# A change to a kernel

A Trainium2 kernel in raw Bass. Each change is traced through the code before it is run; then its result is given, and at the end why.

## The inputs

From the reference program:

~~~python
D_MODEL = 1024
BATCH = 1
SEQ = 256
DEPTH = 2
D_MIX = D_MODEL
D_MLSTM = D_MIX // 2
D_SB = D_MIX - D_MLSTM
H_MLSTM = 4
DH_MLSTM = D_MLSTM // H_MLSTM
H_SB = 8
DH_SB = D_SB // H_SB
CONV_K = 4
MLSTM_CHUNK = 64
SB_BLOCK = 128
P_IN = 4 * D_MLSTM + 2 * H_MLSTM + 3 * D_SB
D_FF_DENSE = 2752
N_EXPERTS = 8
TOP_K = 2
D_FF_EXPERT = 3584
N_DENSE_LAYERS = (DEPTH + 1) // 2
N_MOE_LAYERS = DEPTH // 2
EPS = 1e-6
M_INIT = -1e30
kernel_name = 'hybrid_mlstm_stickbreak_moe'
_drawn_inputs = setup_inputs
def setup_inputs(seed: int = 0) -> dict:
    key = jax.random.key(seed)
    ks = jax.random.split(key, 20)
    f32 = jnp.float32
    nrm = lambda k, shape, fan_in: jax.random.normal(k, shape, f32) * (fan_in ** -0.5)
    return {
        'x': jax.random.normal(ks[0], (BATCH, SEQ, D_MODEL), f32),
        'norm_mix_g': 1.0 + 0.02 * jax.random.normal(ks[1], (DEPTH, D_MODEL), f32),
        'w_in': nrm(ks[2], (DEPTH, D_MODEL, P_IN), D_MODEL),
        'b_igate': 0.1 * jax.random.normal(ks[3], (DEPTH, H_MLSTM), f32),
        'b_fgate': 3.0 + 3.0 * jax.random.uniform(ks[4], (DEPTH, H_MLSTM), f32),
        'conv_w': nrm(ks[5], (DEPTH, CONV_K, 2 * D_MLSTM), CONV_K),
        'conv_b': 0.02 * jax.random.normal(ks[6], (DEPTH, 2 * D_MLSTM), f32),
        'g_mlstm': 1.0 + 0.02 * jax.random.normal(ks[7], (DEPTH, D_MLSTM), f32),
        'g_sb': 1.0 + 0.02 * jax.random.normal(ks[8], (DEPTH, D_SB), f32),
        'w_out': nrm(ks[9], (DEPTH, D_MIX, D_MODEL), D_MIX),
        'norm_ffn_g': 1.0 + 0.02 * jax.random.normal(ks[10], (DEPTH, D_MODEL), f32),
        'ffn_w_gate': nrm(ks[11], (N_DENSE_LAYERS, D_MODEL, D_FF_DENSE), D_MODEL),
        'ffn_w_up': nrm(ks[12], (N_DENSE_LAYERS, D_MODEL, D_FF_DENSE), D_MODEL),
        'ffn_w_down': nrm(ks[13], (N_DENSE_LAYERS, D_FF_DENSE, D_MODEL), D_FF_DENSE),
        'w_router': nrm(ks[14], (N_MOE_LAYERS, D_MODEL, N_EXPERTS), D_MODEL),
        'moe_w_gate': nrm(ks[15], (N_MOE_LAYERS, N_EXPERTS, D_MODEL, D_FF_EXPERT), D_MODEL),
        'moe_w_up': nrm(ks[16], (N_MOE_LAYERS, N_EXPERTS, D_MODEL, D_FF_EXPERT), D_MODEL),
        'moe_w_down': nrm(ks[17], (N_MOE_LAYERS, N_EXPERTS, D_FF_EXPERT, D_MODEL), D_FF_EXPERT),
        'norm_final_g': 1.0 + 0.02 * jax.random.normal(ks[18], (D_MODEL,), f32),
    }
def setup_inputs(seed=0):
    import zlib
    import numpy as np
    out = dict(_drawn_inputs(seed))
    spreads = {}
    factors = {'b_igate': 38.205,
     'conv_b': 3.439,
     'g_mlstm': 2.902,
     'norm_final_g': 8.381,
     'g_sb': 3.972,
     'norm_ffn_g': 3.289}
    for name, (base, spread) in spreads.items():
        noise = np.random.default_rng([zlib.crc32(name.encode()), seed]).standard_normal(out[name].shape)
        drawn = base * np.exp(spread * noise) if base else spread * noise
        out[name] = __import__('jax').numpy.asarray(drawn.astype(out[name].dtype))
    for name, factor in factors.items():
        out[name] = (out[name] * factor).astype(out[name].dtype)
    return out
~~~

## The kernel

This version passes the check below. Parts that the changes do not touch are left out, as marked.

~~~python
from contextlib import ExitStack
import concourse.bass as bass
from concourse import mybir
F32 = mybir.dt.float32
F32R = mybir.dt.float32r
BF16 = mybir.dt.bfloat16
I32 = mybir.dt.int32
U32 = mybir.dt.uint32
ALU = mybir.AluOpType
ACT = mybir.ActivationFunctionType
AX = mybir.AxisListType
P = 128
TT = 2
D = 1024
KC = D // P
# ... lines 16 to 23 left out
F_DENSE = 2752
F_EXPERT = 3584
E = 8
FB = 512
NEG = -1e30
EPS = 1e-6
NRAW = 6
NSPLIT = 3
PIECE = 2048
QS, KS, VS, QM, KM, VM, OM = range(7)
BLOCKS = 7
FIRST_COLUMN = [SBC, SBC + 512, SBC + 1024, 0, DM, 2 * DM, 3 * DM]
OUT_PIECES = (2, 3, 0, 1)
MIX_PIECES = 2 * BLOCKS + 4
DENSE_FULL = F_DENSE // FB
TAIL = F_DENSE - DENSE_FULL * FB
FFN_PIECES = 6 * DENSE_FULL + 3
EB = F_EXPERT // FB
JOB_PIECES = 6 * EB
MIX_BASE = [0, MIX_PIECES + FFN_PIECES]
FFN_BASE = MIX_PIECES
# ... lines 45 to 52 left out
def gate_piece(f, half):
    return half if f == 0 else 4 + 6 * (f - 1) + half
def down_piece(f, half, blocks):
    return 8 + 6 * f + half if f < blocks - 1 else 6 * blocks - 2 + half
class Loop:
    def __init__(self):
        self.reg, self.per = None, {}
    def at(self, kind, value):
        return value if self.reg is None else self.reg * self.per[kind] + value
DUMP = E * P
def trunk(nc, x, w_in, b_igate, b_fgate, conv_w, conv_b, g_mlstm, g_sb, w_out,
# ... lines 64 to 68 left out
    with ExitStack() as ctx:
        def sb(name, shape, dt=F32):
            return ctx.enter_context(nc.sbuf_tensor(name, shape, dt))
        def sem(name):
            return ctx.enter_context(nc.semaphore(name))
        raw = sb("raw", [P, NRAW, PIECE])
        whi = sb("whi", [P, NSPLIT, PIECE], F32R)
        wlo = sb("wlo", [P, NSPLIT, PIECE], F32R)
# ... lines 77 to 79 left out
        xT_hi = sb("xT_hi", [P, KC, TT * P], F32R)
        xT_lo = sb("xT_lo", [P, KC, TT * P], F32R)
        with nc.sbuf_tensor("shift", [P, HM, 384], F32) as shift:
            pass
        hid_hi = sb("hid_hi", [P, 2, 1024], F32R)
        hid_lo = sb("hid_lo", [P, 2, 1024], F32R)
# ... lines 86 to 89 left out
        more = sb("more", [P, 1664])
# ... lines 91 to 97 left out
        ident = sb("ident", [P, P])
        ident_b = sb("ident_b", [P, P], BF16)
        zero_b = sb("zero_b", [P, P], BF16)
# ... lines 101 to 123 left out
        rstd = sb("rstd", [P, 2])
# ... lines 125 to 139 left out
        ps = ctx.enter_context(nc.psum_tensor("ps", [P, 8, 512], F32))
# ... lines 141 to 151 left out
        silu = scratch[:, 0:1024]
        prod = scratch[:, 1024:2048]
# ... lines 154 to 162 left out
        def token_scale(v):
            return rb[:].rearrange("p (o t) -> p o t", o=1).to_broadcast([P, v, TT * P])
# ... lines 165 to 175 left out
        arrived = [sem(f"arrived{i}") for i in range(NRAW)]
        hi_ready = sem("hi_ready")
        lo_ready = sem("lo_ready")
        piece_used = sem("piece_used")
# ... lines 180 to 190 left out
        gT_in = sem("gT_in")
        hT_ps = sem("hT_ps")
        hT_hi_ready = sem("hT_hi_ready")
        hT_ready = sem("hT_ready")
# ... lines 195 to 202 stand in the diff
        gain_in = [sem("gain_in0"), sem("gain_in1")]
        eps_ready = sem("eps_ready")
        consts = sem("consts")
# ... lines 206 to 215 left out
        rstd_ready = sem("rstd_ready")
# ... lines 217 to 256 left out
        sil_ready = sem("sil_ready")
        prod_ready = sem("prod_ready")
        hid_hi_ready = sem("hid_hi_ready")
        hid_ready = sem("hid_ready")
# ... lines 261 to 301 left out
        block = ctx.enter_context(nc.Block())
        Y_ROUTE, Y_FINAL = 8, 10
        MIX_SEAM, FFN_SEAM, ROUTE_SEAM = (0, 2), 1, 3
        PER_JOB = {"piece": JOB_PIECES, "block": EB, "job": 1, "tile": TT, "half": 2, "stored": 16,
                   "part": 2 * TT}
        @block.sync
        def _(sp):
            loop = Loop()
            def load(i, parts):
                if loop.reg is not None or i >= NRAW:
                    sp.wait_ge(lo_ready, loop.at("piece", i - NRAW + 1))
                for place, src in parts:
                    sp.dma_start(place, src).then_inc(arrived[i % NRAW], 16)
# ... lines 315 to 337 left out
            def first_rows_of(i, part, to):
                sp.dma_start(raw[:, i, PIECE // 2 * part:PIECE // 2 * (part + 1)]
# ... lines 340 to 342 left out
                             .rearrange("(k p) n -> p k n", p=P)).then_inc(to, 16)
# ... lines 344 to 352 left out
            wg, wu, wd = ffn_w_gate[0], ffn_w_up[0], ffn_w_down[0]
            for half in range(2):
                cols(n + half, wg, half, 0)
            for half in range(2):
                cols(n + 2 + half, wu, half, 0)
            with sp.Fori(0, DENSE_FULL - 1) as r:
                loop.reg, loop.per = r, {"piece": 6}
                for half in range(2):
                    cols(n + 4 + half, wg, half, (r + 1) * FB)
                for half in range(2):
                    cols(n + 6 + half, wu, half, (r + 1) * FB)
                for half in range(2):
                    two_rows(n + 8 + half, wd, r * FB + 256 * half)
# ... lines 366 to 374 stand in the diff
                n += 1
            v = raw[:, n % NRAW, :].rearrange("p (k n) -> p k n", k=2)
            load(n, [(v[:, 0], wd[c0:c0 + P, :]), (v[:, 1], wd[F_DENSE - P:, :])])
            mixer(1)
            def job(e, next_rows=False):
# ... lines 380 to 382 left out
                for f in range(EB):
                    for w, o in ((moe_w_gate, 0), (moe_w_up, 2)):
                        for half in range(2):
                            cols(n + gate_piece(f, half) + o, expert(w), half, f * FB)
# ... lines 387 to 411 left out
            for t in range(TT):
                for c in range(2):
# ... lines 414 to 417 left out
                    cs = slice(512 * c, 512 * c + 512)
                    sp.dma_start(out[0, t * P:(t + 1) * P, cs], y[:, t, cs]).then_inc(stored, 16)
            sp.wait_ge(stored, 16 * 2 * TT)
        @block.gpsimd
        def _(pool):
# ... lines 423 to 426 left out
            pool.memset(zero_b[:], 0.0).then_inc(zero_ready, 1)
# ... lines 428 to 588 left out
        def _(act):
            loop = Loop()
            done = [0]
# ... lines 592 to 596 left out
            def split(i):
                act.wait_ge(arrived[i % NRAW], arrival(i, loop))
                if loop.reg is not None or i >= NSPLIT:
                    act.wait_ge(piece_used, loop.at("piece", i - NSPLIT + 1))
                act.activation(whi[:, i % NSPLIT, :], raw[:, i % NRAW, :], ACT.Copy
                               ).then_inc(hi_ready, 1)
            def split_upto(i):
                while done[0] <= i:
                    split(done[0])
                    done[0] += 1
            def tables(name):
                act.preload_act_table_set(name)
            def square(u, m):
# ... lines 610 to 619 left out
                cs = slice(512 * c, 512 * c + 512)
# ... lines 621 to 630 left out
            def hT_copy(s, half, to, upto=KC):
                act.wait_ge(hT_ps, 4 * (s - 1) + 2 * half + TT)
                for c in range(min(4, upto - 4 * half)):
                    k = 4 * half + c
                    if s == FFN_SEAM and k == 2 * OUT_PIECES[3]:
                        act.wait_ge(piece_used, MIX_BASE[0] + MIX_PIECES)
# ... lines 637 to 643 stand in the diff
                    act.wait_ge(xT_ps, 2 * q + t + 1)
                    act.activation(xT_hi[:, 4 * half:4 * half + 4, t * P:(t + 1) * P],
                                   ps[:, bank + t, :].rearrange("p (c t) -> p c t", t=P), ACT.Copy
                                   ).then_inc(xT_hi_ready, 1)
            def seam(s):
                square(s, 0)
                square(s, 1)
                hT_copy(s, 0, xT_hi)
# ... lines 652 to 656 left out
            def mixer(l):
                n, q, s = MIX_BASE[l], 2 * l, MIX_SEAM[l]
                if l == 0:
                    def xT_high(k0, k1):
                        for k in range(k0, k1):
                            act.activation(xT_hi[:, k, :], xT_f[:, k, :], ACT.Copy,
                                           scale=gT[:, s, k:k + 1]).then_inc(hT_hi_ready, 1)
                    def high_part(i, c0, c1, ready):
                        act.activation(whi[:, i, c0:c1], raw[:, i, c0:c1], ACT.Copy).then_inc(ready, 1)
# ... lines 666 to 685 left out
                    act.activation(wif_hi[:], wif[:], ACT.Copy).then_inc(wif_hi_ready, 1)
# ... lines 687 to 765 left out
                for b in range(BLOCKS):
                    for half in range(2):
# ... lines 768 to 785 left out
                        if i == 11:
                            tables("silu_and_others")
                            for g in range(2):
                                act.wait_ge(conv_done, 4 * l + 2 * g + 2)
                                act.activation(qkc[:, 4 * g:4 * g + 4, :], qkc[:, 4 * g:4 * g + 4, :],
                                               ACT.Silu).then_inc(silu_done, 1)
# ... lines 792 to 812 left out
                split_upto(n + 2 * BLOCKS + 3)
                xT_copy_half(q + 1, 0, 0)
                split_upto(n + 2 * BLOCKS + 4)
                split_upto(n + 2 * BLOCKS + 5)
# ... lines 817 to 819 left out
            tables("sqrt_and_others")
            act.wait_ge(eps_ready, 1)
            mixer(0)
# ... lines 823 to 862 stand in the diff
            square(s, 1)
            hT_copy(s, 0, xT_f)
            square(s, 2)
# ... lines 866 to 869 left out
            split_upto(MOE_BASE + 2)
# ... lines 871 to 875 left out
            def gathered(o):
                for half in range(2):
                    act.wait_ge(xg_ps, loop.at("half", 2 * o + half + 1))
                    act.activation(xT_hi[:, 4 * half:4 * half + 4, 0:P],
                                   ps[:, 2 + half, :].rearrange("p (c t) -> p c t", t=P),
                                   ACT.Copy).then_inc(xg_hi_ready, 1)
            def scatter_matrix():
                act.wait_ge(scatT_ps, loop.at("job", 2 - E))
                act.activation(scatT[:], ps[:, 6, 0:256].rearrange("p (t c) -> p t c", t=TT),
                               ACT.Copy).then_inc(scatT_ready, 1)
            def e_silu(i, f):
                act.wait_ge(piece_used, loop.at("piece", n + i + 1))
                act.activation(silu[:, 0:512], ps[:, 2 * (f % 2), :], ACT.Silu).then_inc(e_sil, 1)
            def hid_high(f):
                act.wait_ge(e_hidT, loop.at("block", f + 1))
                if f >= 2:
                    act.wait_ge(piece_used, loop.at("piece", n + down_piece(f - 2, 1, EB) + 1))
                act.activation(hid_hi[:, f % 2, 0:512], ps[:, 4 + f % 2, :], ACT.Copy
                               ).then_inc(e_hid_hi, 1)
            def rest_of_job(then_next):
                for i in range(4, JOB_PIECES + (4 if then_next else 0)):
# ... lines 897 to 902 left out
                    for f in range(1, EB):
                        if i == gate_piece(f, 1):
                            hid_high(f - 1)
                            act.wait_ge(e_prod, loop.at("block", f))
# ... lines 907 to 909 left out
                    if i == JOB_PIECES - 1:
                        for c in range(2):
                            if c == 0:
                                act.wait_ge(o_sum, loop.at("job", 1))
                            else:
                                act.wait_ge(piece_used, loop.at("piece", n + JOB_PIECES))
# ... lines 916 to 968 left out
        def _(dve):
            loop = Loop()
            done = [0]
# ... lines 972 to 981 left out
            def split(i):
                dve.wait_ge(hi_ready, loop.at("piece", i + 1))
                dve.tensor_tensor(wlo[:, i % NSPLIT, :], raw[:, i % NRAW, :],
                                  whi[:, i % NSPLIT, :].bitcast(F32), ALU.subtract).then_inc(lo_ready, 1)
            def split_upto(i):
                while done[0] <= i:
                    split(done[0])
                    done[0] += 1
            gains_in = {1: 32, 4: 32, 5: 48, 6: 48}
            def norm_rows():
                dve.wait_ge(gain_in[0], gains_in[6])
                for t in range(TT):
                    dve.wait_ge(rms_ready, TT * 4 + t + 1)
                    dve.reciprocal(rstd[:, t:t + 1], rms[:, t:t + 1]).then_inc(rstd_ready, 1)
                    dve.wait_ge(rstd_ready, 4 + t + 1)
                    for c in range(2):
                        cs = slice(512 * c, 512 * c + 512)
# ... lines 999 to 1001 left out
            def reciprocals(s):
                dve.wait_ge(rms_ready, TT * (s + 1))
                dve.reciprocal(rstd[:], rms[:]).then_inc(rstd_ready, 1)
                dve.wait_ge(rstd_ready, s + 1)
            def token_diagonal(s):
                reciprocals(s)
                for t in range(TT):
                    dve.tensor_scalar(diag[:, t, :], ident[:], rstd[:, t:t + 1], None, ALU.mult
                                      ).then_inc(diag_ready, 1)
            def hT_rest(s, half):
                for c in range(4):
# ... lines 1013 to 1015 left out
                    dve.scalar_tensor_tensor(xT_lo[:, k, :], turned(s, half, c), gT[:, s, k:k + 1],
                                             xT_hi[:, k, :].bitcast(F32), ALU.mult, ALU.subtract
                                             ).then_inc(hT_ready, 1)
            def seam(s, used, first_piece):
# ... lines 1020 to 1026 stand in the diff
                    dve.wait_ge(xT_hi_ready, 2 * q + t + 1)
                    v = slice(4 * half, 4 * half + 4), slice(t * P, (t + 1) * P)
                    dve.tensor_tensor(xT_lo[:, v[0], v[1]],
                                      ps[:, bank + t, :].rearrange("p (c t) -> p c t", t=P),
                                      xT_hi[:, v[0], v[1]].bitcast(F32), ALU.subtract
                                      ).then_inc(xT_ready, 1)
# ... lines 1033 to 1039 stand in the diff
                    def xT_low(k0, k1):
                        for k in range(k0, k1):
                            dve.wait_ge(hT_hi_ready, k + 1)
                            dve.scalar_tensor_tensor(xT_lo[:, k, :], xT_f[:, k, :], gT[:, s, k:k + 1],
                                                     xT_hi[:, k, :].bitcast(F32), ALU.mult,
                                                     ALU.subtract).then_inc(hT_ready, 1)
                    def low_part(i, c0, c1, ready):
                        dve.tensor_tensor(wlo[:, i, c0:c1], raw[:, i, c0:c1],
                                          whi[:, i, c0:c1].bitcast(F32), ALU.subtract
# ... lines 1049 to 1065 left out
                    done[0] = 2
                    split_upto(n + 2)
                    dve.wait_ge(wif_hi_ready, 1)
                    dve.tensor_tensor(wif_lo[:], wif[:], wif_hi[:].bitcast(F32), ALU.subtract
                                      ).then_inc(wif_ready, 1)
                    dve.wait_ge(ident_ready, 1)
                    token_diagonal(s)
                    dve.wait_ge(consts, CONSTS)
                else:
# ... lines 1075 to 1081 stand in the diff
                        ins = dve.scalar_tensor_tensor(qsT[:], bank, DHS ** -0.5, token_scale(4),
                                                       ALU.mult, ALU.mult)
                    else:
                        g = b - QM
                        to = ksT[:] if b == KS else qkp[:, 4 * g:4 * g + 4, 3:259]
                        ins = dve.tensor_tensor(to, bank, token_scale(4), ALU.mult)
                    ins.then_inc(cols_out, 1)
                def convolve(g, part):
# ... lines 1090 to 1228 left out
            def add_row(used, s, m):
                if m < 3:
                    dve.wait_ge(sums_out, 3 * (s - 1) + m + 1)
                else:
                    dve.wait_ge(piece_used, used)
                c, t = m // TT, m % TT
                part = h[:, t, 512 * c:512 * c + 512]
                dve.tensor_tensor(part, part, ps[:, 4 + 2 * t + c, :], ALU.add).then_inc(h_ready, 1)
            def add_rows(used, s):
                for m in range(4):
                    if m == 3:
                        hT_rest(s, 0)
# ... lines 1241 to 1295 stand in the diff
                if part == 0:
                    dve.wait_ge(hi_ready, i + 1)
                c = slice(PIECE // 2 * part, PIECE // 2 * (part + 1))
                ins = dve.tensor_tensor(wlo[:, i % NSPLIT, c], raw[:, i % NRAW, c],
                                        whi[:, i % NSPLIT, c].bitcast(F32), ALU.subtract)
                if part == 0:
# ... lines 1302 to 1312 left out
            for k in range(ROUTE_ACT, KC):
                dve.tensor_scalar(xT_f[:, k, :], turned(s, 1, k - 4), gT[:, s, k:k + 1], None, ALU.mult
                                  ).then_inc(hT_ready, 1)
# ... lines 1316 to 1474 left out
        def _(pe):
            loop = Loop()
            def passes(acc, x_hi, x_lo, w_hi, w_lo, start, stop, weights_move):
                for m, (a, b) in enumerate(((x_hi, w_hi), (x_lo, w_hi), (x_hi, w_lo))):
                    lhs, rhs = (a, b) if weights_move else (b, a)
                    ins = pe.matmul(acc, lhs, rhs, start=start and m == 0, stop=stop and m == 2,
                                    skip_group_check=True)
                return ins
            def piece(i, k):
                pe.wait_ge(lo_ready, loop.at("piece", i + 1))
                return (whi[:, i % NSPLIT, :].rearrange("p (k n) -> p k n", k=k),
                        wlo[:, i % NSPLIT, :].rearrange("p (k n) -> p k n", k=k))
            def keep_busy(n, bank):
                for _ in range(n):
                    pe.matmul(ps[:, bank, 0:P], zero_b[:], zero_b[:], start=True, stop=True,
                              skip_group_check=True)
            def transpose_y(tiles, half, t, bank):
                pe.wait_ge(y_ready, tiles + t + 1)
                for c in range(4):
                    c0 = 512 * half + c * P
# ... lines 1495 to 1497 left out
            def transpose_h(s, half, t):
                pe.wait_ge(h_ready, 4 * (s - 1) + 2 * half + t + 1)
                if half == 1 and s < ROUTE_SEAM:
                    pe.wait_ge(hT_ready, 8 * s + 4)
                for c in range(4):
                    c0 = 512 * half + c * P
                    ins = pe.transpose(turned(s, half, c)[:, t * P:(t + 1) * P], h[:, t, c0:c0 + P],
                                       ident[:])
                ins.then_inc(hT_ps, 1)
            def first_columns_out(i, half, s):
                if i > 1:
                    pe.wait_ge(lo_ready, i + 1)
                hi, lo = (v[:, i % NSPLIT, :].rearrange("p (k n) -> p k n", k=4) for v in (whi, wlo))
                for two in range(2):
                    both = (2 * two, 2 * two + 1)
                    order = [(c, k) for c in range(4) for k in both]
                    if i == 0:
                        order = [(c, k) for k in both for c in range(4)]
                    if i == 1:
                        pe.wait_ge((second_lo, lo_ready)[two], (1, 2)[two])
                    for c, k in order:
                        acc = ps[:, c // 2, 256 * (c % 2):256 * (c % 2) + 256]
                        kk = 4 * half + k
                        if c == 0:
                            pe.wait_ge(hT_ready, 8 * s + kk + 1)
                            if i == 0:
                                pe.wait_ge(*((first_lo, k + 1) if k < 3 else (lo_ready, 1)))
                        ins = passes(acc, xT_hi[:, kk, :], xT_lo[:, kk, :],
                                     hi[:, k, c * P:(c + 1) * P], lo[:, k, c * P:(c + 1) * P],
                                     start=half == 0 and k == 0 and c % 2 == 0,
                                     stop=half == 1 and k == 3, weights_move=False)
                    if half == 0 and two == 0 and s:
                        for t in range(TT):
                            transpose_h(s, 1, t)
                ins.then_inc(piece_used, 1)
# ... lines 1533 to 1539 stand in the diff
                ins.then_inc(rb_ps, 1)
            def pair_sums(l, p):
                if p == 3:
                    pe.wait_ge(softp_ready, 4 * l + p + 1)
# ... lines 1544 to 1548 left out
                for a in range(2):
                    z = ps[:, 4 + a, :]
                    if p == 3:
                        later, all_ = tri_neg[:].bitcast(F32), neg1[:].bitcast(F32)
                        pe.matmul(z[:, 0:256], later, softp[:, a, 0:256], start=False, stop=False,
                                  skip_group_check=True)
                        pe.matmul(z[:, P:256], all_, softp[:, a, 256:384], start=False, stop=True,
                                  skip_group_check=True)
                        ins = pe.matmul(z[:, 256:384], later, softp[:, a, 256:384], start=False,
                                        stop=True, skip_group_check=True)
                    else:
                        for part, v in enumerate((soft_hi, soft_lo)):
                            pe.matmul(z[:, 0:384], tri_neg[:], v[:, a, :], start=False, stop=False,
                                      skip_group_check=True)
# ... lines 1563 to 1565 left out
            def columns_out(i, half, bank, between=None):
                hi, lo = piece(i, 4)
                for c in range(4):
                    acc = ps[:, bank + c // 2, 256 * (c % 2):256 * (c % 2) + 256]
                    for k in range(4):
                        kk = 4 * half + k
                        ins = passes(acc, xT_hi[:, kk, :], xT_lo[:, kk, :],
                                     hi[:, k, c * P:(c + 1) * P], lo[:, k, c * P:(c + 1) * P],
                                     start=half == 0 and k == 0 and c % 2 == 0,
                                     stop=half == 1 and k == 3, weights_move=False)
                    if c == 1 and between is not None:
                        pair_sums(*between)
                ins.then_inc(piece_used, 1)
            def tokens_out(i, half, bank, between=None):
                hi, lo = piece(i, 4)
                for t in range(TT):
                    s = slice(t * P, (t + 1) * P)
                    for k in range(4):
                        kk = 4 * half + k
                        ins = passes(ps[:, bank + t, :], xT_hi[:, kk, s], xT_lo[:, kk, s],
                                     hi[:, k, :], lo[:, k, :], start=half == 0 and k == 0,
                                     stop=half == 1 and k == 3, weights_move=True)
                    if t == 0 and between is not None:
                        pair_sums(*between)
                ins.then_inc(piece_used, 1)
            def two_rows_out(i, hi_of, lo_of, first, last, chunks=(0, 1), tiles=(0, 1), seam=None):
                hi, lo = piece(i, 2)
                order = [(t, c) for t in tiles for c in range(2)]
                if last:
                    order = [(t, c) for c in range(2) for t in tiles]
                for m, (t, c) in enumerate(order):
                    s = slice(c * 512, (c + 1) * 512)
                    for kk in chunks:
                        ins = passes(ps[:, 4 + 2 * t + c, :], hi_of(kk, t), lo_of(kk, t),
                                     hi[:, kk, s], lo[:, kk, s], start=first and kk == 0,
                                     stop=last and kk == 1, weights_move=True)
                    if last and m < 3:
                        ins.then_inc(sums_out, 1)
                    if last and m in (1, 2):
                        transpose_h(seam, 0, m - 1)
                if 1 in chunks and 1 in tiles:
                    ins.then_inc(piece_used, 1)
            def mixer(l):
# ... lines 1609 to 1667 left out
                def pair_values(p):
# ... lines 1669 to 1673 left out
                    for a in range(2):
# ... lines 1675 to 1678 left out
                        pe.matmul(ps[:, 7, o1], aT[:, a, P:256], vs[:, 0, s], start=True, stop=False,
                                  skip_group_check=True)
# ... lines 1681 to 1714 left out
                def out_rows(i, chunks=(0, 1), tiles=(0, 1)):
                    c0 = 2 * OUT_PIECES[i]
                    two_rows_out(n + 2 * BLOCKS + i,
                                 lambda kk, t: xT_hi[:, c0 + kk, t * P:(t + 1) * P],
                                 lambda kk, t: xT_lo[:, c0 + kk, t * P:(t + 1) * P],
                                 first=i == 0, last=i == 3, chunks=chunks, tiles=tiles, seam=s + 1)
# ... lines 1721 to 1738 left out
                out_rows(3)
            pe.wait_ge(zero_ready, 1)
            keep_busy(BEFORE_X, 6)
# ... lines 1742 to 1808 stand in the diff
                if m in (1, 2):
                    transpose_h(MIX_SEAM[1], 0, m - 1)
            ins.then_inc(piece_used, 1)
            mixer(1)
            s = ROUTE_SEAM
            def logits(k):
                if k < ROUTE_ACT:
                    pe.wait_ge(hT_hi_ready, 8 * s + k + 1)
                else:
                    pe.wait_ge(hT_ready, 8 * s + k - ROUTE_ACT + 1)
                for t in range(TT):
                    ins = pe.matmul(ps[:, 4 + 2 * t, 0:WIDE], xT_f[:, k, t * P:(t + 1) * P],
                                    wr[:, E * k:E * k + WIDE], start=k == 0, stop=k == KC - 1,
                                    skip_group_check=True)
# ... lines 1823 to 1831 left out
            logits(KC - 1).then_inc(route_ps, 1)
# ... lines 1833 to 1836 left out
            pe.matmul(ps[:, 5, 8:16], ones_b[:], ch[:, 0], start=True, stop=False,
                      skip_group_check=True)
            pe.matmul(ps[:, 5, 8:16], tri[:], ch[:, 1], start=False, stop=True, skip_group_check=True)
            for t in range(TT):
                ins = pe.matmul(ps[:, 5, 16:24], ones_b[:], ch[:, t], start=t == 0, stop=t == 1,
                                skip_group_check=True)
# ... lines 1843 to 1845 left out
            def gather(o, first=False):
                if o:
                    pe.wait_ge(x_slots_in, loop.at("stored", 16))
                else:
                    pe.wait_ge(slots_ready, TT if loop.reg is None else loop.at("tile", 6 - 2 * E))
                for c in range(KC):
# ... lines 1852 to 1854 left out
                    to = first_rows(c) if first else ps[:, 2 + c // 4, P * (c % 4):P * (c % 4) + P]
# ... lines 1856 to 1907 left out
            def scatter():
                for c in range(2):
                    pe.wait_ge(o_ready, loop.at("half", c + 3 - 2 * E))
                    for t in range(TT):
                        bank = ps[:, 2 + 2 * t + c, :]
                        pe.matmul(bank, scatT[:, t, :], o_hi[:, c, :], start=True, stop=False,
                                  skip_group_check=True)
# ... lines 1915 to 1923 left out
            def rest_of_job(then_next):
                for f in range(1, EB):
                    if f >= 2:
                        pe.wait_ge(e_prod, loop.at("block", f - 1))
# ... lines 1928 to 1954 left out
            with pe.Fori(E, JOBS) as j:
                with pe.If(j < jobs):
                    loop.reg = j
                    pe.wait_ge(job_done, loop.at("job", 1))
                    start_of_job()
# ... lines 1960 to 1966 stand in the diff
        'w_out', 'norm_ffn_g', 'ffn_w_gate', 'ffn_w_up', 'ffn_w_down', 'w_router', 'moe_w_gate',
        'moe_w_up', 'moe_w_down', 'norm_final_g']
def kernel(**inputs):
# ... lines 1970 to 1997 left out
~~~

## The check

Each version is built for the chip and then run in the instruction-level simulator with its race detector on. The run must end, and the outputs must be finite and agree with the reference within bounds. A version can fail by a data race, a semaphore race, a deadlock, NaN or inf, wrong values, a read of memory that it has not written, or a refusal by the build. The simulator fills memory that was never written with NaN and refuses most reads of bytes that still belong to an earlier tile. The race detector takes semaphore waits and drains, with what follows from them, as order. Queue order serves between TensorE's matmuls and transposes, except in the row-tile case below; on another engine it does not order a compute instruction's write after an earlier compute instruction's read, whatever the distance. It also counts as data races, when nothing orders them, two engines on one PSUM bank and 32-partition quadrant, reads included; two matmuls from different row tiles of one tiling mode into one bank and quadrant; and two Pool instructions in which different Q7 cores both read or both write the same 16 partitions, the cores being counted from each operand's start partition. A wait on an engine's compute instruction covers its earlier compute instructions. Most reads of SBUF or PSUM bytes last written under another tensor's name are refused, padding included.

## Change 1, to the kernel above

~~~diff
--- before.py
+++ after.py
@@ -195,8 +195,9 @@
         diag_ready = sem("diag_ready")
         rb_ps = sem("rb_ps")
         rb_ready = sem("rb_ready")
-        scaled = sem("scaled")
-        up_scaled = sem("up_scaled")
+        dense_hidT = sem("dense_hidT")
+        tail_zeros = sem("tail_zeros")
+        tail_prod = sem("tail_prod")
         xg_first = sem("xg_first")
         xg_first_hi = sem("xg_first_hi")
         exp_summed = sem("exp_summed")
@@ -366,9 +367,11 @@
             loop.reg = None
             n += 6 * DENSE_FULL - 2
             c0 = DENSE_FULL * FB
-            for w in (wg, wu):
-                v = raw[:, n % NRAW, 0:KC * TAIL].rearrange("p (k n) -> p k n", k=KC)
-                load(n, [(v, w[:, c0:].rearrange("(k p) n -> p k n", p=P))])
+            for half in range(2):
+                v = raw[:, n % NRAW, 0:8 * TAIL].rearrange("p (k n) -> p k n", k=4)
+                load(n, [(v[:, :, TAIL * m:TAIL * m + TAIL],
+                          w[half * 512:(half + 1) * 512, c0:].rearrange("(k p) n -> p k n", p=P))
+                         for m, w in enumerate((wg, wu))])
                 n += 1
             for half in range(2):
                 two_rows(n, wd, c0 - FB + 256 * half)
@@ -637,7 +640,7 @@
                     act.activation(to[:, k, :], turned(s, half, c), ACT.Copy,
                                    scale=gT[:, s, k:k + 1]).then_inc(hT_hi_ready, 1)
             def rb_copy(s):
-                act.wait_ge(rb_ps, s + 1)
+                act.wait_ge(rb_ps, s // 2 + 1)
                 act.activation(rb[:], ps[:, 5, 0:256], ACT.Copy).then_inc(rb_ready, 1)
             def xT_copy_half(q, half, bank):
                 for t in range(TT):
@@ -823,40 +826,46 @@
             seam(FFN_SEAM)
             split_upto(FFN_BASE + 2)
             tables("silu_and_others")
-            def gate_silu(f, width=1024):
-                act.wait_ge(scaled, loop.at("block", f + 1))
-                act.activation(silu[:, 0:width], silu[:, 0:width], ACT.Silu).then_inc(sil_ready, 1)
-            def hid_high_dense(f, width=1024):
-                act.wait_ge(prod_ready, loop.at("block", f + 1))
-                act.activation(hid_hi[:, f % 2, 0:width], prod[:, 0:width], ACT.Copy
-                               ).then_inc(hid_hi_ready, 1)
+            def gate_silu(f, last_piece, width=512):
+                act.wait_ge(piece_used, last_piece)
+                if f == 0:
+                    act.wait_ge(rstd_ready, FFN_SEAM + 1)
+                else:
+                    act.wait_ge(prod_ready, loop.at("half", TT * f))
+                for t in range(TT):
+                    act.activation(silu[:, 512 * t:512 * t + width], ps[:, t, 0:width], ACT.Silu,
+                                   scale=rstd[:, t:t + 1]).then_inc(sil_ready, 1)
+            def hid_high_dense(f, width=512):
+                for t in range(TT):
+                    act.wait_ge(dense_hidT, loop.at("half", TT * f + t + 1))
+                    act.activation(hid_hi[:, f % 2, 512 * t:512 * t + width], ps[:, 2 + t, 0:width],
+                                   ACT.Copy).then_inc(hid_hi_ready, 1)
             n = FFN_BASE
             for i in range(4):
-                if i == 1:
-                    rb_copy(FFN_SEAM)
                 split_upto(n + i + 3)
                 if i == 1:
-                    gate_silu(0)
-            hid_high_dense(0)
+                    gate_silu(0, n + 2)
             with act.Fori(0, (DENSE_FULL - 1) // 2) as r:
-                loop.reg, loop.per = r, {"piece": 12, "block": 2}
+                loop.reg, loop.per = r, {"piece": 12, "half": 2 * TT}
                 for f in (1, 2):
                     for i in range(6):
                         split(n + 4 + 6 * (f - 1) + i + 3)
+                        if i == 0:
+                            hid_high_dense(f - 1)
                         if i == 1:
-                            gate_silu(f)
-                        if i == 3:
-                            hid_high_dense(f)
+                            gate_silu(f, loop.at("piece", n + gate_piece(f, 1) + 1))
             loop.reg = None
             done[0] = n + 4 + 24 + 3
             n += 6 * DENSE_FULL - 2
             for i in range(4):
                 split_upto(n + i + 3)
                 if i == 0:
-                    gate_silu(DENSE_FULL, 512)
+                    hid_high_dense(DENSE_FULL - 1)
+                if i == 1:
+                    gate_silu(DENSE_FULL, n + 2, TAIL)
                     tables("sqrt_and_others")
-                if i == 1:
-                    hid_high_dense(DENSE_FULL, 512)
+                if i == 2:
+                    hid_high_dense(DENSE_FULL, 2 * P)
             mixer(1)
             s = ROUTE_SEAM
             square(s, 0)
@@ -1020,7 +1029,10 @@
                 add_rows(used, s)
                 split_upto(first_piece + 1)
                 hT_rest(s, 1)
-                token_diagonal(s)
+                if s == FFN_SEAM:
+                    reciprocals(s)
+                else:
+                    token_diagonal(s)
                 split_upto(first_piece + 2)
             def xT_rest_half(q, half, bank):
                 for t in range(TT):
@@ -1033,7 +1045,7 @@
             def mixer(l):
                 n, q, s = MIX_BASE[l], 2 * l, MIX_SEAM[l]
                 if l:
-                    dve.wait_ge(hid_ready, DENSE_FULL + 1)
+                    dve.wait_ge(hid_ready, TT * (DENSE_FULL + 1))
                 dve.memset(qkp[:, :, 0:3], 0.0).then_inc(dve_step, 1)
                 steps[0] += 1
                 if l == 0:
@@ -1075,7 +1087,7 @@
                     seam(s, n, n)
                 def evacuate(b):
                     dve.wait_ge(piece_used, n + 2 * b + 2)
-                    dve.wait_ge(rb_ready, s + 1)
+                    dve.wait_ge(rb_ready, l + 1)
                     bank = ps[:, 2 * (b % 2):2 * (b % 2) + 2, :].rearrange(
                         "p b (c t) -> p (b c) t", t=256)
                     if b == QS:
@@ -1241,55 +1253,55 @@
                     add_row(used, s, m)
             mixer(0)
             seam(FFN_SEAM, FFN_BASE, FFN_BASE)
-            def gate_scale(f, width=1024):
-                dve.wait_ge(piece_used, loop.at("piece", FFN_BASE + gate_piece(f, 1) + 1)
-                            if f < DENSE_FULL else FFN_BASE + 6 * DENSE_FULL - 1)
-                if f == 0:
-                    dve.wait_ge(rb_ready, FFN_SEAM + 1)
-                else:
-                    dve.wait_ge(prod_ready, loop.at("block", f))
-                dve.tensor_tensor(silu[:, 0:width].rearrange("p (c t) -> p c t", t=256),
-                                  ps[:, 0:width // 512, :].rearrange("p b (c t) -> p (b c) t", t=256),
-                                  token_scale(width // 256), ALU.mult).then_inc(scaled, 1)
-            def hidden(f, width=1024):
-                dve.wait_ge(piece_used, loop.at("piece", FFN_BASE + gate_piece(f, 1) + 3)
-                            if f < DENSE_FULL else FFN_BASE + 6 * DENSE_FULL)
-                dve.tensor_tensor(prod[:, 0:width].rearrange("p (c t) -> p c t", t=256),
-                                  ps[:, 2:2 + width // 512, :].rearrange("p b (c t) -> p (b c) t",
-                                                                         t=256),
-                                  token_scale(width // 256), ALU.mult).then_inc(up_scaled, 1)
-                dve.wait_ge(up_scaled, loop.at("block", f + 1))
-                dve.wait_ge(sil_ready, loop.at("block", f + 1))
-                dve.tensor_tensor(prod[:, 0:width], silu[:, 0:width], prod[:, 0:width], ALU.mult
-                                  ).then_inc(prod_ready, 1)
-                dve.wait_ge(hid_hi_ready, loop.at("block", f + 1))
-                dve.tensor_tensor(hid_lo[:, f % 2, 0:width], prod[:, 0:width],
-                                  hid_hi[:, f % 2, 0:width].bitcast(F32), ALU.subtract
-                                  ).then_inc(hid_ready, 1)
+            def hidden(f):
+                dve.wait_ge(piece_used, loop.at("piece", FFN_BASE + gate_piece(f, 1) + 3))
+                for t in range(TT):
+                    v = slice(512 * t, 512 * t + 512)
+                    dve.wait_ge(sil_ready, loop.at("half", TT * f + t + 1))
+                    dve.scalar_tensor_tensor(prod[:, v], ps[:, 2 + t, :], rstd[:, t:t + 1], silu[:, v],
+                                             ALU.mult, ALU.mult).then_inc(prod_ready, 1)
+            def hid_low_dense(f, width=512):
+                for t in range(TT):
+                    dve.wait_ge(hid_hi_ready, loop.at("half", TT * f + t + 1))
+                    v = slice(512 * t, 512 * t + width)
+                    dve.tensor_tensor(hid_lo[:, f % 2, v], ps[:, 2 + t, 0:width],
+                                      hid_hi[:, f % 2, v].bitcast(F32), ALU.subtract
+                                      ).then_inc(hid_ready, 1)
+            def tail_hidden():
+                for t in range(TT):
+                    dve.memset(prod[:, 512 * t + P:512 * t + TAIL], 0.0).then_inc(tail_zeros, 1)
+                for t in range(TT):
+                    dve.wait_ge(sil_ready, TT * DENSE_FULL + t + 1)
+                    dve.wait_ge(tail_zeros, TT)
+                    for c0, c1, to in ((0, P, 0), (P, TAIL, TAIL)):
+                        ins = dve.scalar_tensor_tensor(
+                            prod[:, 512 * t + to:512 * t + to + c1 - c0], ps[:, t, TAIL + c0:TAIL + c1],
+                            rstd[:, t:t + 1], silu[:, 512 * t + c0:512 * t + c1], ALU.mult, ALU.mult)
+                        ins.then_inc(tail_prod, 1)
             n = FFN_BASE
             for i in range(4):
-                if i == 1:
-                    gate_scale(0)
                 split_upto(n + i + 3)
             hidden(0)
             with dve.Fori(0, (DENSE_FULL - 1) // 2) as r:
-                loop.reg, loop.per = r, {"piece": 12, "block": 2}
+                loop.reg, loop.per = r, {"piece": 12, "half": 2 * TT}
                 for f in (1, 2):
                     for i in range(6):
-                        if i == 1:
-                            gate_scale(f)
                         split(n + 4 + 6 * (f - 1) + i + 3)
+                        if i == 0:
+                            hid_low_dense(f - 1)
                         if i == 3:
                             hidden(f)
             loop.reg = None
             done[0] = n + 4 + 24 + 3
             n += 6 * DENSE_FULL - 2
             for i in range(3):
+                split_upto(n + i + 3)
                 if i == 0:
-                    gate_scale(DENSE_FULL, 512)
-                split_upto(n + i + 3)
+                    hid_low_dense(DENSE_FULL - 1)
                 if i == 1:
-                    hidden(DENSE_FULL, 512)
+                    dve.wait_ge(piece_used, n + 2)
+                    tail_hidden()
+            hid_low_dense(DENSE_FULL, 2 * P)
             mixer(1)
             s = ROUTE_SEAM
             def split_half(i, part):
@@ -1533,7 +1545,7 @@
             def token_scales(s):
                 if s == 0:
                     pe.wait_ge(consts, CONSTS)
-                pe.wait_ge(diag_ready, TT * (s + 1))
+                pe.wait_ge(diag_ready, TT * (s // 2 + 1))
                 for t in range(TT):
                     ins = pe.matmul(ps[:, 5, t * P:(t + 1) * P], ones[:, 0:P], diag[:, t, :], start=True,
                                     stop=True, skip_group_check=True)
@@ -1742,67 +1754,90 @@
             pe.wait_ge(ident_ready, 1)
             mixer(0)
             n = FFN_BASE
+            def first_tokens_out(i, half, s):
+                hi, lo = piece(i, 4)
+                for two in range(2):
+                    for t, k in ((t, 2 * two + j) for t in range(TT) for j in range(2)):
+                        kk = 4 * half + k
+                        ts = slice(t * P, (t + 1) * P)
+                        if t == 0:
+                            pe.wait_ge(hT_ready, 8 * s + kk + 1)
+                        ins = passes(ps[:, t, :], xT_hi[:, kk, ts], xT_lo[:, kk, ts],
+                                     hi[:, k, :], lo[:, k, :], start=half == 0 and k == 0,
+                                     stop=half == 1 and k == 3, weights_move=True)
+                    if half == 0 and two == 0:
+                        for t in range(TT):
+                            transpose_h(s, 1, t)
+                ins.then_inc(piece_used, 1)
+            def hid_transposes(f, chunks=4):
+                for t in range(TT):
+                    if f < DENSE_FULL:
+                        pe.wait_ge(prod_ready, TT * f + t + 1)
+                    else:
+                        pe.wait_ge(tail_prod, 2 * t + 2)
+                        pe.wait_ge(hid_ready, TT * f)
+                    for c in range(chunks):
+                        ins = pe.transpose(ps[:, 2 + t, c * P:(c + 1) * P],
+                                           prod[:, 512 * t + c * P:512 * t + (c + 1) * P], ident[:])
+                    ins.then_inc(dense_hidT, 1)
             def gate_up(f):
                 i = n + gate_piece(f, 0)
-                if f:
-                    pe.wait_ge(scaled, loop.at("block", f))
                 for half in range(2):
                     if f == 0:
-                        first_columns_out(i + half, half, FFN_SEAM)
+                        first_tokens_out(i + half, half, FFN_SEAM)
+                        continue
+                    if half == 0:
+                        pe.wait_ge(sil_ready, TT * f)
                     else:
-                        columns_out(i + half, half, 0)
-                if f == 0:
-                    token_scales(FFN_SEAM)
-                else:
-                    pe.wait_ge(up_scaled, loop.at("block", f))
+                        hid_transposes(f - 1)
+                    tokens_out(i + half, half, 0)
+                if f:
+                    pe.wait_ge(hid_ready, TT * f)
                 for half in range(2):
-                    columns_out(i + 2 + half, half, 2)
-            def down(i, f):
-                pe.wait_ge(hid_ready, loop.at("block", f + 1))
+                    tokens_out(i + 2 + half, half, 2)
+            def down(i, f, between=None):
+                pe.wait_ge(hid_ready, TT * (f + 1))
                 for half in range(2):
                     def part(v):
-                        hv = v[:, f % 2, :].rearrange("p (k t) -> p k t", k=4)
-                        return lambda kk, t: hv[:, 2 * half + kk, t * P:(t + 1) * P]
-                    two_rows_out(i + half, part(hid_hi), part(hid_lo), first=False, last=False)
+                        hv = v[:, f % 2, :].rearrange("p (t k c) -> p t k c", t=TT, k=4)
+                        return lambda kk, t: hv[:, t, 2 * half + kk, :]
+                    two_rows_out(i + half, part(hid_hi), part(hid_lo), first=f == 0 and half == 0,
+                                 last=False)
+                    if half == 0 and between is not None:
+                        between()
             gate_up(0)
-            pe.wait_ge(rb_ready, FFN_SEAM + 1)
-            for b in range(4, 8):
-                for c in range(4):
-                    pe.matmul(ps[:, b, c * P:(c + 1) * P], zero_b[:], zero_b[:], start=c == 0,
-                              stop=False, skip_group_check=True)
-            with pe.Fori(0, (DENSE_FULL - 1) // 2) as r:
-                loop.reg, loop.per = r, {"piece": 12, "block": 2}
-                for f in (1, 2):
-                    gate_up(f)
-                    down(n + 8 + 6 * (f - 1), f - 1)
-            loop.reg = None
+            for f in range(1, DENSE_FULL):
+                gate_up(f)
+                down(n + down_piece(f - 1, 0, DENSE_FULL + 1), f - 1)
             n += 6 * DENSE_FULL - 2
-            for m in range(2):
-                pe.wait_ge((scaled, up_scaled)[m], DENSE_FULL)
+            pe.wait_ge(sil_ready, TT * DENSE_FULL)
+            for half in range(2):
+                if half:
+                    hid_transposes(DENSE_FULL - 1)
                 pe.wait_ge(lo_ready, n + 1)
-                hi = whi[:, n % NSPLIT, 0:KC * TAIL].rearrange("p (k n) -> p k n", k=KC)
-                lo = wlo[:, n % NSPLIT, 0:KC * TAIL].rearrange("p (k n) -> p k n", k=KC)
-                for c in range(2):
-                    s = slice(64 * c, 64 * c + P)
-                    for k in range(KC):
-                        ins = passes(ps[:, 2 * m, 256 * c:256 * c + 256], xT_hi[:, k, :],
-                                     xT_lo[:, k, :], hi[:, k, s], lo[:, k, s], start=k == 0,
-                                     stop=k == KC - 1, weights_move=False)
+                hi, lo = (v[:, n % NSPLIT, 0:8 * TAIL].rearrange("p (k n) -> p k n", k=4)
+                          for v in (whi, wlo))
+                for t in range(TT):
+                    ts = slice(t * P, (t + 1) * P)
+                    for k in range(4):
+                        kk = 4 * half + k
+                        ins = passes(ps[:, t, 0:2 * TAIL], xT_hi[:, kk, ts], xT_lo[:, kk, ts],
+                                     hi[:, k, :], lo[:, k, :], start=half == 0 and k == 0,
+                                     stop=half == 1 and k == 3, weights_move=True)
                 ins.then_inc(piece_used, 1)
                 n += 1
-            down(n, DENSE_FULL - 1)
+            down(n, DENSE_FULL - 1, lambda: hid_transposes(DENSE_FULL, 2))
             n += 2
-            pe.wait_ge(hid_ready, DENSE_FULL + 1)
+            pe.wait_ge(hid_ready, TT * (DENSE_FULL + 1))
             hi, lo = piece(n, 2)
-            hv = [v[:, DENSE_FULL % 2, 0:512].rearrange("p (k t) -> p k t", k=2)
+            hv = [v[:, DENSE_FULL % 2, :].rearrange("p (t k c) -> p t k c", t=TT, k=4)
                   for v in (hid_hi, hid_lo)]
             for m in range(4):
                 c, t = m // TT, m % TT
-                ts = slice(t * P, (t + 1) * P)
                 cs = slice(c * 512, (c + 1) * 512)
-                for kk, k0 in ((0, 0), (1, 64)):
-                    ins = passes(ps[:, 4 + 2 * t + c, :], hv[0][k0:, kk, ts], hv[1][k0:, kk, ts],
-                                 hi[k0:, kk, cs], lo[k0:, kk, cs], start=False, stop=kk == 1,
+                for kk in range(2):
+                    ins = passes(ps[:, 4 + 2 * t + c, :], hv[0][:, t, kk, :], hv[1][:, t, kk, :],
+                                 hi[:, kk, cs], lo[:, kk, cs], start=False, stop=kk == 1,
                                  weights_move=True)
                 if m < 3:
                     ins.then_inc(sums_out, 1)
@@ -1960,7 +1995,7 @@
                     rest_of_job(then_next=False)
 def arrival(i, loop):
     last = FFN_BASE + FFN_PIECES - 1
-    more = 16 if i >= last and (i - last) % NRAW == 0 else 0
+    more = 16 * sum(i >= d and (i - d) % NRAW == 0 for d in (last - 4, last - 3, last))
     n = 16 * (i // NRAW + 1) + more
     return n if loop.reg is None else loop.reg * (16 * (loop.per["piece"] // NRAW)) + n
 _INS = ['x', 'w_in', 'b_igate', 'b_fgate', 'conv_w', 'conv_b', 'g_mlstm', 'g_sb',
~~~

### Trace

1. The hunks in order.
   - Semaphores: `scaled` and `up_scaled` go; `dense_hidT`, `tail_zeros`, `tail_prod` come.
   - sync: the two tail pieces now hold four row chunks each of gate and up, interleaved, two DMAs per piece.
   - act: `rb_copy` counts `s // 2 + 1`; `gate_silu` reads PSUM banks 0-1 with scale `rstd`; `hid_high_dense` reads banks 2-3.
   - dve: the FFN seam does `reciprocals` in place of `token_diagonal`; `hid_ready` and `rb_ready` counts change; `hidden` is rewritten; `hid_low_dense`, `tail_hidden` are new.
   - pe: `token_scales` count changes; dense blocks become token-major with transposes; the PE loop is unrolled; the zeroing of banks 4-7 is removed.
   - `arrival` adds 16 for three doubly loaded pieces.

2. Piece arithmetic. F_DENSE=2752, FB=512, so DENSE_FULL=5 and TAIL=192. FFN_PIECES=33. Tail gate pieces are n=FFN_BASE+28 and +29; the down pieces of block 4 are +30, +31; the last is +32. In `arrival`, last=FFN_BASE+32, so last-4 and last-3 are +28 and +29, matching two DMAs each. The residues mod 6 are 2, 3 and 0 relative to `last`, so no piece takes two extras, and each sum only begins at its own piece. Inside the dense act loop the largest index is n+4+6+5+3=18 at r=0, and 30 at r=1. At r=1, f=2, i=3..5 the pieces are 12+4+6+i+3, that is 28, 29, 30. The loop value is computed with `i`=16, 17, 18 plus 12r, so `more` is 0 for 28 and 29. Could the split then read before the second DMA lands?

3. The loop range is checked: (DENSE_FULL-1)//2=2 trips, 12 pieces each, first piece n+7, so trip 0 covers 7..18 and trip 1 covers 19..30. With `done[0] = n + 4 + 24 + 3`=31 that agrees. So pieces 28, 29 and 30 are split inside the loop. For piece 28, `arrival(i, loop)` has i=FFN_BASE+16 and reg=1. `last - 4`=FFN_BASE+28 exceeds i, so the sum is 0. n is 16*((FFN_BASE+16)//6+1), plus reg*16*2. FFN_BASE is MIX_PIECES=18, so i=34, 34//6=5, n=96, plus 32 gives 128. Piece 28 is global 46; its slot 46%6=4 has had pieces 4, 10, ..., 46, eight loads. Before it seven single loads give 112; the first DMA of piece 46 brings 128, both bring 144.

4. So `act.wait_ge(arrived[4], 128)` is met when 16 increments beyond the 112 arrive. Two DMAs on one semaphore are in flight together: gate columns and up columns of piece 46. The wait can be met after the first DMA alone, or by a mixture. The Trainium skill's DMA page warns that two DMAs in flight sharing a semaphore let early engine completions fill the count. The `act.activation(whi[:, i % NSPLIT, :], raw[:, i % NRAW, :], ...)` then reads 2048 columns, including the up columns of `raw[:, 4]` that the second DMA writes. Could another line order it? The sync `load` issues both after `lo_ready`, and nothing else makes act wait for the second.

5. Does the earlier load order help? Slot 4's previous piece 40 was single, and the split of piece 46 is preceded by splits of 41..45, whose waits are on slots 5, 0, 1, 2, 3. None covers slot 4's second DMA. Piece 47 (29) sits in slot 5: i=35, 35//6=5, n=96, plus 32=128; seven prior loads of slot 5 (5, 11, ..., 41) give 112. The same shortfall. Piece 48 is slot 0, single, n=16*(36//6+1)+32=144 with nine loads 0..48: 144, sound.

6. Was the extra in the passing code only for `last`, whose piece 50 is split outside the loop by `split_upto`? Yes: i=50, not in the loop. Later trips in the MoE loop start at an i beyond all three, so the sums apply there. For i=52 (slot 4): 16*9+16=160, and the real total is 8*16+16+16=160. It agrees. The gap is thus limited to the two pieces consumed in the loop. The left-out body of act's `split` lines is printed in full, and `loop.reg` is only cleared after the Fori.

7. A looser wait is also a semaphore matter: a count of 128 on `arrived[4]` can be met by either DMA's increments. Which label comes first? The wait can be met by different increments, both DMAs adding 16 unordered among themselves. In the passing code the last piece also had two DMAs on one semaphore, with a wait for the full total, which is sound since all increments are needed. Here the wait at 128 lies strictly inside the possible 112..144, met by whichever DMA finishes first.

8. PSUM next. `first_tokens_out` starts banks 0 and 1 with `start` once each for half 0, k=0; one group per bank. `transpose_h(s, 1, t)` goes to other left-out places as before. Bank 2-3: `gate_up(1)` transposes `prod` into 2-3 after `prod_ready`, by which DVE has read them; act and dve then read, in order through `hid_hi_ready`; up matmuls wait `hid_ready` 2f. Closed.

9. Gate banks: `tokens_out` for f waits `sil_ready` 2f, after act's reads. `gate_silu` f waits `prod_ready` 2f before overwriting `silu`. `prod` of f is written after up pieces of f, hence after transposes. `hid_hi` slot f%2 is rewritten at f+2 after `dense_hidT`, whose transposes follow `down(f)` on PE; with f-2's down issued earlier, the increment covers it. Sound.

10. Banks 4-7: the zeroing goes, but `down(…, f=0)` gives `first` with start on kk==0, half 0. In `two_rows_out` each (t, c) has its own bank, so each starts once. Tail: `ps[:, t, 0:384]` group per bank; `tail_hidden` reads gate at scaled silu and up at TAIL+c0. Columns 128..191 land at 192..255 of `prod`, zeros at 128..191; the last piece's second half is rows F_DENSE-128.., whose last 64 rows match. `tail_zeros` memset of `prod` follows earlier transposes, covered by `dense_hidT` through `hid_hi_ready`. Values agree.

11. Counts: diag 2*(s//2+1) with MIX_SEAM 0, 2 gives 2 and 4; rb likewise 1 and 2. `rstd_ready` s+1=2 at s=1. These fit.

12. The forecast: the in-loop splits of pieces 28 and 29 wait for one DMA's worth of increments where two write the slot. The wait at 128 (slots 4 and 5) can be met by either DMA's increments, and the raw read is then unordered with the other's write. Both readings rest on one fault; the detector sees the ambiguous wait when it is satisfied, before or with the read. The wait that different increments can meet is judged the first one met, the data race close behind.

Verdict before the run: it fails with a semaphore race (chance of passing: 6 in 100).

### Result

The version failed with a semaphore race.

~~~text
SemaphoreRace: Activation (I-1627) waits for semaphore $104 arrived4 >= 128, which can be met by SP (I-153) (incremented it to 128) and also by SP (I-154) (incremented it to 144): on hardware the wait may pass after either.
~~~

## Trying a fix

Steps 3 to 5 found this fault. `arrived4 >= 128` is piece 46's wait in trip 1. Activation waits after eight increments of 16, while SP I-153 and I-154 make nine, 144. `arrival` must step by 48 from 96 there, and likewise for piece 47 on `arrived5`.

~~~diff
--- before.py
+++ after.py
@@ -1998,5 +1998,8 @@
     more = 16 * sum(i >= d and (i - d) % NRAW == 0 for d in (last - 4, last - 3, last))
     n = 16 * (i // NRAW + 1) + more
-    return n if loop.reg is None else loop.reg * (16 * (loop.per["piece"] // NRAW)) + n
+    if loop.reg is None:
+        return n
+    per = loop.per["piece"]
+    return loop.reg * (16 * (per // NRAW + (i + per in (last - 4, last - 3)))) + n
 _INS = ['x', 'w_in', 'b_igate', 'b_fgate', 'conv_w', 'conv_b', 'g_mlstm', 'g_sb',
         'w_out', 'norm_ffn_g', 'ffn_w_gate', 'ffn_w_up', 'ffn_w_down', 'w_router', 'moe_w_gate',
~~~

The dense loop has two trips. For `i` of 34 and 35 the wait becomes 96 in trip 0 and 144 in trip 1, so both DMAs of pieces 46 and 47 are counted in full. Other in-loop pieces keep their step of 32, and the expert loop starts past these indices. The remaining risk is a second fault in the dense block or in left-out lines, such as other uses of `diag_ready`; the printed counts and bank waits agree. Chance of passing: 85 in 100.

The patched version passed the check.

The patched version passed, so the run confirms that full totals on `arrived4` and `arrived5` close the race; it was not run on a chip. The patch cures the fault: only the expected count changes, and both DMAs and the `act.Fori` loop stay, so nothing is given up. That the expert loop starts past these indices rests on left-out lines. No run tested the change's other hunks one by one.

## Why change 1 failed

The rule is the check's and the message's: a wait must not be satisfiable by different unordered increments. The older kernel kept it by loading each tail piece with one DMA; its doubly loaded piece 50 is split outside the loop, where the index is exact. A chip is exposed too: the Trainium skill's DMA page says that two in-flight DMAs sharing a semaphore can fill a count early, leaving stale data for `whi` (not run).

The trace in hindsight. Steps 3 to 5 decided it, and they hold: the trip-0 index hides the extra increment from `arrival`. The message bears out their count of seven earlier loads on slot 4, some of which stand in left-out lines. The matching shortfall on slot 5 was named by no message; the patched version mends it in the same expression. Step 6's remark on where the MoE indices start rests on left-out lines. The code that steps 8 to 11 weigh is unchanged in the patched version, which passed the check.

To carry over. When a piece gains a second DMA on its semaphore, evaluate the expected count at every place it is consumed; inside a register loop, check whether a test on the index sees the trip-0 value or the real piece.
